# A change to a kernel

A Trainium2 kernel in raw Bass. Each change is traced through the code before it is run; then its result is given, and at the end why.

## The inputs

From the reference program:

~~~python
D_MODEL = 1024
BATCH = 1
SEQ = 256
DEPTH = 1
D_PLE = 256
RWKV_WIDTH = D_MODEL // 2
RWKV_HEAD = 64
RWKV_HEADS = RWKV_WIDTH // RWKV_HEAD
DECAY_LORA = 64
AAA_LORA = 64
GATE_LORA = 128
GN_EPS = RWKV_HEAD * 1e-5
DIFF_WIDTH = D_MODEL // 2
DIFF_HEADS = 4
DIFF_HEAD_DIM = DIFF_WIDTH // DIFF_HEADS // 2
SUBLN_EPS = 1e-5
Q_BLOCK = 128
D_FF = 4 * D_MODEL
NORM_EPS = 1e-6
RWKV_COLS = 3 * RWKV_WIDTH + DECAY_LORA + AAA_LORA + GATE_LORA
ATTN_COLS = 3 * DIFF_WIDTH
GATE_COLS = 2 * D_MODEL
IN_COLS = RWKV_COLS + ATTN_COLS + GATE_COLS
DEPTH_2 = 2
HEAD_DIM = 64
N_HEADS = D_MODEL // HEAD_DIM
D_MIX = N_HEADS * HEAD_DIM
H_A = N_HEADS // 2
H_B = N_HEADS - H_A
H_C = N_HEADS // 2
H_D = N_HEADS - H_C
D_FF_2 = 256 * ((8 * D_MODEL + 3 * 256 - 1) // (3 * 256))
FFN_RES_WEIGHT = 0.5
MOBA_BLOCK = 256
MOBA_TOPK = 3
MOBA_Q_BLOCK = 64
DILATED_BRANCHES = ((128, 1), (512, 4), (2048, 16))
ROPE_THETA = 10000.0
RMS_EPS = 1e-6
N_EVEN = (DEPTH_2 + 1) // 2
def setup_inputs(seed=0):
    out = dict(first_inputs(seed))
    for name, value in second_inputs(seed + 1).items():
        if name != "x":
            out[name + "_2"] = value
    return out
def setup_inputs(seed=0):
    import zlib
    import numpy as np
    out = dict(_drawn_inputs(seed))
    spreads = {}
    factors = {'rwkv_w2': 8.0,
     'rwkv_a0': 3.825,
     'rwkv_a2': 4.428,
     'rwkv_k_k': 7.146,
     'rwkv_k_a': 3.362,
     'rwkv_lnx_w': 3.559,
     'rwkv_lnx_b': 8.0,
     'lam_k1': 2.771,
     'lam_k2': 4.343,
     'norm_ple_g': 8.0,
     'norm_ffn1_2': 4.858,
     'norm_mix_2': 3.583,
     'g_q_b_2': 8.0,
     'g_k_b_2': 8.0,
     'b_f_2': 3.969,
     'g_q_c_2': 8.0,
     'g_k_c_2': 22.07,
     'g_q_d_2': 24.315,
     'g_k_d_2': 23.197,
     'norm_ffn2_2': 5.701}
    for name, (base, spread) in spreads.items():
        noise = np.random.default_rng([zlib.crc32(name.encode()), seed]).standard_normal(out[name].shape)
        drawn = base * np.exp(spread * noise) if base else spread * noise
        out[name] = jnp.asarray(drawn.astype(out[name].dtype))
    for name, factor in factors.items():
        out[name] = (out[name] * factor).astype(out[name].dtype)
    return out
~~~

## The kernel

This version passes the check below. Parts that the changes do not touch are left out, as marked.

~~~python
import math
from contextlib import ExitStack
import numpy as np
import concourse.bass as bass
from concourse import mybir
F = mybir.dt.float32
R = mybir.dt.float32r
ALU = mybir.AluOpType
ACT = mybir.ActivationFunctionType
AX = mybir.AxisListType
S = 256
D = 1024
EPS = 1e-6
# ... lines 14 to 18 left out
NSPL = 3
PIECE = 2048
FINE = 2
PAIRS = 4
CHUNK = 64
PART_AT = {"Q0": 0, "Q1": 512, "K0": 1024, "K1": 1536, "V0": 2048, "V1": 2560}
# ... lines 25 to 34 left out
    def deep(name, layer, kt, c0, w=1024):
# ... lines 36 to 38 left out
    def into_x(name, layer, kt, turn=0):
# ... lines 40 to 60 left out
    for layer in range(2):
# ... lines 62 to 75 left out
    at, n = {}, 0
    for name, w in COLS:
        at[name] = n
# ... lines 79 to 84 left out
    at, n = {}, 0
    for name, w in CONSTS:
        at[name] = (n, w)
# ... lines 88 to 90 left out
    at, n = const_at()
# ... lines 92 to 130 left out
    at, n = {}, 0
    for name, w in SMALL:
        at[name] = (n, w)
        n += w
    return at, n
class Sig:
    def __init__(self, sem):
        self.sem = sem
        self.n = 0
    def add(self):
        self.n += 1
        return self.n
class Named(Sig):
    def __init__(self, sem):
        Sig.__init__(self, sem)
        self.at = {}
# ... lines 147 to 158 left out
def program(nc, ws, xin, pin, colsin, constin, smallin, rowin, out):
    plan = stream_plan()
    CA, NCOL = col_at()
    KA, NK = const_at()
    SA, NS_ = small_at()
    with ExitStack() as ctx:
        def sem(name):
            return ctx.enter_context(nc.semaphore(name))
# ... lines 167 to 175 left out
        used = Sig(sem("piece_used"))
        full = [sem(f"bank_full{i}") for i in range(8)]
        free = [sem(f"bank_free{i}") for i in range(8)]
        dve_own = sem("dve_own")
        act_own = sem("act_own")
# ... lines 181 to 189 stand in the diff
        rwkv_a = Named(sem("rwkv_act"))
        rwkv_k = Named(sem("rwkv_keys"))
        rwkv_v = Named(sem("rwkv_dve"))
        eye_v = Sig(sem("with_eye"))
        diff_a = Sig(sem("diff_act"))
        diff_v = Sig(sem("diff_dve"))
        gate_a = Sig(sem("gate_act"))
        merge_v = Sig(sem("merge_dve"))
        merge_a = Sig(sem("merge_act"))
        half_a = Sig(sem("half_act"))
        ff_v = Sig(sem("ff_dve"))
        ff_a = Sig(sem("ff_act"))
        ple_a = Sig(sem("ple_act"))
        ple_v = Sig(sem("ple_dve"))
        fin_v = Sig(sem("final_dve"))
        fin_a = Sig(sem("final_act"))
        tab_ready = Sig(sem("rope_tables"))
        qn_a = [Sig(sem(f"qk_act{j}")) for j in range(2)]
        qn_v = [Sig(sem(f"qk_dve{j}")) for j in range(2)]
        fg_a = Sig(sem("forget_act"))
        fg_v = Sig(sem("forget_dve"))
        head_a = Sig(sem("head_act"))
        head_v = Sig(sem("head_dve"))
# ... lines 213 to 224 left out
        X = fixed("X", [128, 2, D])
# ... lines 226 to 230 left out
        st = fixed("st", [128, 352])
# ... lines 232 to 250 left out
        def K(name, rows=128):
# ... lines 252 to 259 left out
        def cK(name, i):
            o, _ = KA[name]
# ... lines 262 to 264 left out
        rstd = [st[:, 4:5], st[:, 5:6]]
# ... lines 266 to 282 left out
        low = ar.here()
# ... lines 284 to 295 left out
        sq = ar([128, 4, S])
# ... lines 297 to 301 left out
        sw2, r2, k2, kk2 = (t.rearrange("p c (b n) -> p c b n", b=2) for t in (sw[:, :, :], rT, kT, kkb[:, :, :]))
# ... lines 303 to 313 left out
        TB = [[c_ar([128, 8, 64]) for _ in range(6)],
# ... lines 315 to 317 left out
        m1 = [TB[blk][4][:, :, :].rearrange("p (c m) n -> p c (m n)", m=2) for blk in range(2)]
        m2 = [TB[blk][5][:, :, :].rearrange("p (c m) n -> p c (m n)", m=2) for blk in range(2)]
# ... lines 320 to 371 left out
        pair = {"h": (HH, HL), "ob": (obH, obL), "oa": (oaH, oaL), "m": (mH, mL), "s": (sH, sL),
                "p": (pH, pL), "a": (aH, aL), "am": (amH, amL)}
        script = []
# ... lines 375 to 386 left out
        def emit(kind, **fields):
            for eng in [k for k in fields if k in due]:
                cur[0] = max(cur[0], due[eng]) + fields.pop(eng)
                due[eng] = cur[0]
                cur[0] += HANDOVER
            fields["kind"] = kind
            script.append(fields)
            return fields
        def take(scratch=False):
# ... lines 396 to 462 left out
        def cols_step(i, j, u, k, nk, src, slot, needs, wide=False):
# ... lines 464 to 494 left out
        def wide_piece(name, layer, c, needs, begin, evac):
            piece_check(name, layer, 0, c)
            i = next_piece[0]
            yield from split(i)
            sls = []
            for u in range(2):
                yield from room(1)
                sls.append(take())
                for k in range(0, 8, FINE):
                    cols_step(i, 0, u, k, 8, "h", sls[u], needs, True)
                    if k + FINE < 8:
                        yield "pe"
                begin(sls[u], c, u)
                if u == 1:
                    piece_done(i, sls[1])
                    evac(sls[1], c, i + NSPL, sls[0])
# ... lines 511 to 522 stand in the diff
                for n, (name, layer, c, begin, evac) in enumerate(jobs):
                    assert plan[i0 + n][:5] == (name, layer, 0, 8, c)
                    for u in range(2):
                        if half == 0:
                            yield from room(1)
                            sls[n, u] = take()
                        for k in range(4 * half, 4 * half + 4, FINE):
                            cols_step(i0 + n, 0, u, k, 8, "h", sls[n, u], needs, True)
                            if k + FINE == 8:
# ... lines 532 to 549 stand in the diff
            if src == "h":
                cur[0] = max(cur[0], h_due[b, kt // 4])
            cur[0] = max(cur[0], lo_due[i])
            emit("rows", pe=3 * 0.227, i=i, b=b, c=cut, k=k, kt=kt, per=per, src=src, slot=slot, opens=opens,
                 closes=closes, uses=uses, need=unmet(need))
        def rows_mat(name, layer, kts, c, width, src, needs, evac, holds=False):
# ... lines 556 to 560 left out
            for n in range(np_):
# ... lines 562 to 564 left out
                for b in range(2):
                    for h in range(nh):
                        closes = n == np_ - 1
                        last = (b, h) == (1, nh - 1)
# ... lines 569 to 584 left out
        def rows_into_x(name, layer, kts, src, needs, evac, nm, have=None, turn=0):
# ... lines 586 to 636 left out
        xt = {(b, h): (x_in[b][h], 16) for b in range(2) for h in range(2)}
        def nothing():
            pass
        class Norm:
# ... lines 641 to 654 left out
            def low(self, b, h):
                self.v[b, h] = h_lo.add()
                emit("n_low", dve=0.7, b=b, h=h, n=self.v[b, h])
                h_due[b, h] = cur[0]
            def stat(self, b, h):
                table = not self.squares and self.table
                if not self.squares:
# ... lines 662 to 674 stand in the diff
                    self.low(0, 0)
                    emit_hi(j)
                    self.first_piece = j
                elif (b, h) == (0, 1):
                    self.part(1, 0)
                    self.low(1, 0)
                    self.stat(0, 0)
                elif (b, h) == (1, 1):
# ... lines 683 to 686 left out
                    self.low(0, 1)
                    self.last_piece = j
            def finish(self, rows=True):
                def a():
# ... lines 691 to 697 stand in the diff
                        self.diag()
                    emit_hi(self.last_piece)
                    emit_lo(self.last_piece)
                return [a, b, nothing, nothing, nothing, self.rows] if rows else [a, b]
            def diag(self):
                self.at_diag = diag_ready.add()
                emit("n_diag", dve=0.6, v=self.rstd)
            def rows(self):
                sl = take()
                emit("n_rows", pe=0.5, dve=0.45, slot=sl, v_diag=self.at_diag)
                give(sl)
                self.done = True
            def h_needs(self, k, b=None):
                return (h_lo.sem, self.v[1 if b is None else b, k // 4])
        class FinalNorm(Norm):
            def __init__(self, gname):
                Norm.__init__(self, gname)
                f = CA["final_norm_g"]
                emit("f_gain", a=self.g, b=cols[:, f:f + 8], v=fin_v.add())
# ... lines 717 to 726 left out
            def follow(self, b, h, j):
# ... lines 728 to 736 left out
                elif (b, h) == (1, 1):
# ... lines 738 to 741 left out
                    self.low(0, 1)
            def finish(self):
                def a():
                    self.part(1, 1)
                    self.stat(0, 1)
                    emit_hi(self.last_piece)
                    self.gain(0, 0)
                    self.low(1, 1)
# ... lines 750 to 775 stand in the diff
            cur[0] = 0.0
            for _ in gen:
                cur[0] = 0.0
        def weave(tracks, fill, pool=(), depth=0):
# ... lines 780 to 782 left out
            def begin(gen, filler=False, pooled=False, serves=False, lead=0.0):
# ... lines 784 to 797 left out
            while pool or not all(x["serves"] for x in live):
# ... lines 799 to 824 left out
                elif x["eng"] is None:
                    x["eng"] = "pe"
                    x["stuck"] = len(script) == n
            weaving[0] = False
# ... lines 829 to 835 stand in the diff
        nm.low(0, 0)
        nm.low(1, 0)
# ... lines 838 to 841 left out
        nm.low(0, 1)
        nm.low(1, 1)
        emit_hi(1)
        nm.stat(0, 0)
        nm.stat(1, 0)
# ... lines 847 to 853 stand in the diff
        emit_lo(2)
        emit("shift_prep")
# ... lines 856 to 961 left out
        def rwkv_block(blk):
# ... lines 963 to 965 left out
            def score(l, r, outs, over=None):
                yield "pe"
                yield from room(2)
                sls = [take(), take()]
# ... lines 970 to 976 left out
            def prods(*jobs):
                sls = []
# ... lines 979 to 1007 left out
            last = at_[5]
# ... lines 1009 to 1022 left out
        def rwkv_chain():
            old = None
            for blk in range(2):
# ... lines 1026 to 1028 left out
                for q in range(2):
                    w = state["own", blk]
                    if old:
                        yield "pe"
                        yield from room(2)
                        sls = [take(), take()]
# ... lines 1035 to 1060 left out
        def rwkv_out(blk):
# ... lines 1062 to 1073 left out
            sls = [take(), take()]
# ... lines 1075 to 1112 left out
        def gates():
            while ("gn_root", 1) not in state or "d_root" not in state or ("gB", 1) not in state:
                yield None
            for g in "BA":
                for half in range(2):
                    yield "act"
                    emit("gate_sig", act=1.1 + 1.3 * (gate_a.n == 0), g=g, half=half, slot=state["g" + g, half],
                         table=gate_a.n == 0, v=gate_a.add())
# ... lines 1121 to 1247 left out
        for c in range(0, 1024, 512):
            straight(cols_piece("w_proj_a", 0, c, "oa", lambda k: (rwkv_v.sem, max(rwkv_v.at["oal0"], rwkv_v.at["oal1"])), pa))
        emit("x_again", v=merge_v.n)
# ... lines 1251 to 1257 stand in the diff
        r_at = {}
        def relu_half(sl, c, u):
            r_at[c, u] = second_half("relu", sl, c, u, f_at.get(c // 128 - 4))
        def relu(sl, c, nxt, other):
            n = c // 128
            emit("relu", slot=sl, other=other, n=n, halves=(r_at[c, 0], r_at[c, 1]), v_r=ff_v.add(), v_hi=ff_a.add(), v=ff_v.add())
# ... lines 1264 to 1266 left out
        spread(wide_two([("w_ff1", 0, 0, relu_half, relu), ("w_ff1", 0, 256, relu_half, relu)], nm.h_needs), nm.finish())
        for c in range(512, 4096, 256):
            straight(wide_piece("w_ff1", 0, c, nm.h_needs, relu_half, relu))
        emit("p_split", v_hi=ple_a.add(), v=ple_v.add())
        p_v = ple_v.n
        plo_at = {}
# ... lines 1273 to 1279 stand in the diff
            emit("ple_gate", slot=sl, b=b, h=h, rstd=gate_nm.rstd, plo=plo_at[b, h], x=xt[b, h], v=ple_v.add())
            xt[b, h] = (ple_v.sem, ple_v.n)
        gate_nm = nm
        nm = FinalNorm("norm_ffn1_2")
        straight(rows_into_x("w_ple_gate", 0, 8, "h", gate_nm.h_needs, ple_gate, nm))
        def swiglu(n, layer, nm, nxt_nm):
            at_ = {}
            sig = {}
            halves = {}
            def gate_half(sl, c, u):
                halves["gate", c, u] = second_half("gate", sl, c, u, at_.get(c // 128 - 4))
            def up_half(sl, c, u):
                halves["up", c, u] = second_half("up", sl, c, u, at_.get(c // 128 - 4))
            def gate(sl, c, nxt, other):
# ... lines 1294 to 1296 left out
            def up(sl, c, nxt, other):
                m = c // 128
                emit("up", slot=sl, other=other, halves=(halves["up", c, 0], halves["up", c, 1]), j=(c // 256) % 2, m=m, sig=sig[c], v_u=ff_v.add(), v_hi=ff_a.add(), v=ff_v.add(),
# ... lines 1300 to 1302 left out
                    next_split["lo"] = nxt + 1
                    lo_due[nxt] = cur[0]
# ... lines 1305 to 1315 stand in the diff
            wn = ("w_in_ab_2", "w_in_cd_2")[layer]
            q_at, k_at, v_at, m_at = {}, {}, {}, {}
            todo = []
            over = set()
            def finish():
                for _ in range(2):
                    yield "pe"
                for f in nm.finish():
                    if f is not nothing:
                        f()
                        yield "pe"
# ... lines 1327 to 1354 left out
            def normed(part):
# ... lines 1356 to 1361 left out
                def evac(sl, b, h):
                    slots.append(sl)
                    if b == 1:
                        todo.append((slots, qk_, g, gs, n0, 0.125 if qk_ == "Q" else 1.0))
# ... lines 1366 to 1383 left out
            def vv(half):
                def evac(sl, b, h):
                    emit("vv", act=0.7, slot=sl, b=b, h=half, rstd=nm.rstd)
                    if b == 1:
                        v_at[half] = (free[sl.b], sl.n)
                return evac
            def turned(qk_, c0, scale, at):
                def evac(sl, c, nxt):
                    n = (c - c0) // 128
                    emit("qk_a", dve=0.75, slot=sl, qk=qk_, n=n, scale=scale)
                    at[n] = at[n + 1] = (free[sl.b], sl.n)
                    if nxt:
                        emit_lo(nxt)
# ... lines 1397 to 1399 left out
            def projections():
                for part in PARTS[layer]:
                    if part[0] == "V":
                        yield from rows_mat(wn, 0, 8, PART_AT[part], 512, "h", nm.h_needs, vv(int(part[1])))
                    elif layer == 0 and part[1] == "0":
                        while not nm.done:
                            yield None
                        c0, scale, at = PART_AT[part], 0.125 if part == "Q0" else 1.0, q_at if part == "Q0" else k_at
# ... lines 1408 to 1489 left out
            tracks = [finish(), norms(0, count), norms(1, count)]
            if layer == 1:
                tracks.append(forget())
# ... lines 1493 to 1502 stand in the diff
        def tensor_program(e):
            def claim(sl):
                if sl.n > 1:
                    e.wait_ge(free[sl.b], sl.n - 1)
            def read_out(sl):
                e.wait_ge(free[sl.b], sl.n)
            def half(n):
# ... lines 1510 to 1517 left out
            for s in script:
# ... lines 1519 to 1683 left out
                elif kind == "solve":
# ... lines 1685 to 1687 left out
                    m, src, rows = TB[s["blk"]][s["m"]], TB[s["blk"]][s["src"]], half(s["q"])
# ... lines 1689 to 1692 left out
                elif kind == "state":
# ... lines 1694 to 1696 left out
                    blk, rows = s["blk"], half(s["q"])
# ... lines 1698 to 1791 left out
                elif kind == "sb_z":
# ... lines 1793 to 1797 left out
                    for c0, k0, q0, q1 in ((0, 0, 0, 256), (256, 128, 128, 256)):
                        for p, z in enumerate(s["slots"]):
                            rows = slice(64 * p, 64 * p + 64)
# ... lines 1801 to 1812 left out
                elif kind == "soft":
# ... lines 1814 to 1820 left out
                    for q, (a0, a1) in enumerate(((0, 128), (128, 384))):
                        for p, z in enumerate(s["slots"]):
                            rows = slice(64 * p, 64 * p + 64)
# ... lines 1824 to 1853 left out
        def scalar_program(e):
            own = [0]
            def ready(sl):
                e.wait_ge(full[sl.b], sl.f)
            def read_out(sl):
                e.wait_ge(free[sl.b], sl.n)
            def after_own():
                own[0] += 1
                e.wait_ge(act_own, own[0])
            for s in script:
                kind = s["kind"]
                sl = s.get("slot")
                if kind == "hi":
# ... lines 1867 to 1870 left out
                    e.copy(hi[j % NSPL][:, :], raw[j % NRAW][:, :]).then_inc(hi_ready, 1)
# ... lines 1872 to 1875 left out
                elif kind == "n_stat":
# ... lines 1877 to 1882 left out
                    if s["v"] > 1:
                        e.wait_ge(x_squared.sem, s["v"] - 1)
                    if s["scaled"]:
                        e.wait_ge(fin_a.sem, s["scaled"])
# ... lines 1887 to 1898 stand in the diff
                    e.wait_ge(fin_v.sem, s["v"])
                    if s["v_a"] > 1:
                        e.wait_ge(fin_a.sem, s["v_a"] - 1)
# ... lines 1902 to 1917 stand in the diff
                        e.activation(X[:, b, :], X[:, b, :], ACT.Copy, scale=st[:, 164 + b:165 + b]).then_inc(fin_a.sem, 1)
                elif kind == "shift_old":
                    read_out(sl)
                    c, u_ = s["c"] // 128, ub[s["i"]]
                    e.activation(C[:, c, :], u_[:, 0, 1:S + 1], ACT.Copy, scale=st[:, 128 + c:129 + c])
                    e.activation(C[:, c + 1, :], u_[:, 1, 1:S + 1], ACT.Copy,
                                 scale=st[:, 129 + c:130 + c]).then_inc(c_part.sem, 1)
# ... lines 1925 to 1939 left out
                elif kind == "mid_exp":
                    e.preload_act_table_set(LN_EXP)
                    e.wait_ge(rwkv_v.sem, rwkv_v.at["mid"])
                    e.activation(emid, mid2, ACT.Exp, scale=-GAMMA).then_inc(rwkv_a.sem, 1)
                elif kind == "decay_exp":
                    e.wait_ge(rwkv_v.sem, rwkv_v.at["cx"])
                    e.activation(EP[:, :, :, :], cum[:, :, :, :], ACT.Exp, scale=-GAMMA).then_inc(rwkv_a.sem, 1)
                    e.activation(sw[:, :, :], sw[:, :, :], ACT.Exp, scale=-GAMMA).then_inc(rwkv_a.sem, 1)
                    e.wait_ge(rwkv_a.sem, rwkv_a.at["ep"])
                    e.activation(cum[:, :, :, :], cum[:, :, :, :], ACT.Exp, scale=GAMMA).then_inc(rwkv_a.sem, 1)
# ... lines 1950 to 1958 left out
                elif kind == "kk_root":
                    for x in s["slots"]:
                        read_out(x)
                    e.activation(sq[:, :, :], sq[:, :, :], ACT.Ln, scale=float(2 ** 30)).then_inc(act_own, 1)
                    after_own()
                    e.activation(sq[:, :, :], sq[:, :, :], ACT.Exp, scale=-0.5, bias=lnsh).then_inc(rwkv_k.sem, 1)
# ... lines 1965 to 1984 left out
                elif kind == "solve_out":
                    rows = slice(64 * s["q"], 64 * s["q"] + 64)
# ... lines 1987 to 2043 left out
                    e.wait_ge(rstd_ready.sem, s["rstd"])
# ... lines 2045 to 2060 left out
                    e.copy(half_to[s["to"]][s["j"]][:, s["u"], :], b2(sl)[:, 1, :]).then_inc(half_a.sem, 1)
# ... lines 2062 to 2073 left out
                    e.wait_ge(rstd_ready.sem, s["rstd"])
# ... lines 2075 to 2085 left out
                    e.wait_ge(rstd_ready.sem, s["rstd"])
# ... lines 2087 to 2101 left out
                elif kind == "vv":
                    e.wait_ge(rstd_ready.sem, s["rstd"])
                    ready(sl)
                    e.activation(VV[:, s["b"], 512 * s["h"]:512 * s["h"] + 512], banks[sl.b][:, :], ACT.Copy,
                                 scale=rstd[s["b"]]).then_inc(free[sl.b], 1)
# ... lines 2107 to 2148 left out
        def vector_program(e):
            own = [0]
            def ready(sl):
                e.wait_ge(full[sl.b], sl.f)
            def read_out(sl):
                e.wait_ge(free[sl.b], sl.n)
            def after_own():
                own[0] += 1
                e.wait_ge(dve_own, own[0])
            def newton(y, m, t, to):
                e.tensor_tensor(t, y, y, ALU.mult).then_inc(dve_own, 1)
                after_own()
                e.tensor_tensor(t, t, m, ALU.mult).then_inc(dve_own, 1)
                after_own()
                e.tensor_scalar(t, t, -0.5, 1.5, ALU.mult, ALU.add).then_inc(dve_own, 1)
                after_own()
                return e.tensor_tensor(to, y, t, ALU.mult)
# ... lines 2166 to 2170 left out
            def add_halves(s, to):
                kind, j = s["kind"], s.get("j", s.get("n", 0) // 2 % 2)
                for u, x in enumerate((s["other"], s["slot"])):
                    e.wait_ge(half_a.sem, s["halves"][u])
                    e.tensor_tensor(to[:, u, :], b2(x)[:, 0, :], half_to[kind][j][:, u, :], ALU.add).then_inc(free[x.b], 1)
# ... lines 2176 to 2182 left out
            for s in script:
# ... lines 2184 to 2187 left out
                elif kind == "n_part":
                    b, h, n = s["b"], s["h"], s["n"]
                    g = s["g"][:, 4 * h:4 * h + 4].rearrange("p (k o) -> p k o", o=1)
                    if n > 2:
                        e.wait_ge(h_lo.sem, n - 2)
                    ready(sl)
                    e.tensor_tensor(n4[n % 2], b4(sl), bc(g, 2, 128), ALU.mult).then_inc(free[sl.b], 1)
                elif kind == "n_low":
                    b, h, n = s["b"], s["h"], s["n"]
                    hh = HH[:, 4 * h:4 * h + 4, 128 * b:128 * b + 128]
# ... lines 2198 to 2215 stand in the diff
                    e.tensor_scalar(dg[:, 1, :], ident, rstd[1], None, ALU.mult).then_inc(diag_ready.sem, 1)
                elif kind == "n_rows":
                    ready(sl)
                    e.tensor_copy(RB[:, :], banks[sl.b][:, 0:256]).then_inc(free[sl.b], 1)
                    read_out(sl)
                elif kind == "f_gain":
                    e.tensor_tensor(st[:, 150:158], s["a"], s["b"], ALU.mult).then_inc(fin_v.sem, 1)
                    e.wait_ge(fin_v.sem, s["v"])
                elif kind == "f_scale":
                    o = slice(512 * s["h"], 512 * s["h"] + 512)
                    e.wait_ge(s["turned"][0], s["turned"][1])
# ... lines 2227 to 2262 stand in the diff
                    o_ = CA["rwkv_mu"]
                    kk0, ka0 = CA["rwkv_k_k"], CA["rwkv_k_a"]
# ... lines 2265 to 2269 left out
                    e.tensor_scalar(st[:, 146:150], cols[:, ka0:ka0 + 4], -1.0, 1.0, ALU.mult, ALU.add).then_inc(dve_own, 1)
# ... lines 2271 to 2281 left out
                elif kind == "scan":
# ... lines 2283 to 2288 left out
                    t.then_inc(dve_own, 1)
# ... lines 2290 to 2294 left out
                    e.wait_ge(rwkv_v.sem, rwkv_v.at["cc"])
                    e.tensor_tensor(sw4, cum4, sw4, ALU.subtract).then_inc(rwkv_v.sem, 1)
                elif kind == "kk_max":
                    u = s["u"]
                    ready(sl)
                    e.tensor_scalar(sq[:, 2 * u:2 * u + 2, :], b2(sl), 1e-24, None, ALU.max).then_inc(free[sl.b], 1)
                elif kind == "kk_norm":
                    e.wait_ge(rwkv_k.sem, rwkv_k.at["rn"])
                    e.tensor_tensor(kkb[:, :, :], kkb[:, :, :], sq[:, :, :], ALU.mult).then_inc(rwkv_v.sem, 1)
                elif kind == "alpha_beta":
                    e.wait_ge(rwkv_v.sem, rwkv_v.at["kk"])
                    e.wait_ge(rwkv_a.sem, rwkv_a.at["in"])
                    e.tensor_tensor(AR[:, :, :, 0, :], kk2, sw2, ALU.mult).then_inc(dve_own, 1)
# ... lines 2308 to 2319 left out
                elif kind == "rho":
                    e.wait_ge(c_ready.sem, 5)
                    e.wait_ge(rwkv_a.sem, max(rwkv_a.at["ep"], rwkv_a.at["emid"]))
                    e.tensor_tensor(AR[:, :, :, 1, :], r2, EP[:, :, :, :], ALU.mult).then_inc(rwkv_v.sem, 1)
# ... lines 2324 to 2361 left out
                elif kind == "from_out":
                    rows = slice(64 * s["q"], 64 * s["q"] + 64)
# ... lines 2364 to 2426 left out
                    e.wait_ge(diff_a.sem, s["v_a"])
# ... lines 2428 to 2551 left out
                    e.scalar_tensor_tensor(dst, b2(sl), s["scale"], RB2, ALU.mult, ALU.mult).then_inc(free[sl.b], 1)
# ... lines 2553 to 2556 left out
                    e.wait_ge(qn_a[j].sem, s["v_a"])
# ... lines 2558 to 2561 left out
                elif kind == "qn_scale":
# ... lines 2563 to 2565 left out
                    e.wait_ge(qn_a[j].sem, s["v_a"])
                    newton(sy, ss, sz, sr).then_inc(dve_own, 1)
                    after_own()
                    for b, x in enumerate(s["slots"]):
                        root = sr[:, 8 * b:8 * b + 8].rearrange("p (h o) -> p h o", o=1)
# ... lines 2571 to 2573 left out
                elif kind == "qn_rope":
# ... lines 2575 to 2583 left out
                    else:
                        e.tensor_tensor(z4[:, :, :, 0:32], q4[:, :, :, 32:64], tab(gs[:, :, 0:32]), ALU.mult)
                        e.tensor_tensor(z4[:, :, :, 32:64], q4[:, :, :, 0:32], tab(gs[:, :, 32:64]),
                                        ALU.mult).then_inc(dve_own, 1)
                        after_own()
                        e.tensor_tensor(q4, q4, tab(g[:, :, :]), ALU.mult).then_inc(dve_own, 1)
                        after_own()
                        e.tensor_tensor(q4, q4, z4, ALU.add).then_inc(qn_v[j].sem, 1)
                elif kind == "fg_w":
                    e.wait_ge(fg_a.sem, s["v_a"])
# ... lines 2594 to 2600 left out
                elif kind == "fg_sum":
                    z, x = cf[:, 0, :], cf[:, 1, :]
                    e.wait_ge(fg_a.sem, s["v_a"])
                    e.scalar_tensor_tensor(z, z, 0.0, x, ALU.min, ALU.subtract).then_inc(dve_own, 1)
                    after_own()
                    e.tensor_tensor_scan(x, bc(K("ones128", 8)[:, 0:1], 1, 256), z, 0.0, ALU.mult,
                                         ALU.add).then_inc(dve_own, 1)
                    after_own()
                    e.tensor_scalar(z, x, -1.0, None, ALU.mult).then_inc(fg_v.sem, 1)
                elif kind == "sb_keep":
                    E, ET = Eb[s["i"]], ETb[s["i"]]
                    e.wait_ge(head_a.sem, s["z"])
                    e.scalar_tensor_tensor(E[:, :, :], ET[:, :, :], 0.0, E[:, :, :], ALU.max, ALU.add).then_inc(dve_own, 1)
# ... lines 2614 to 2635 left out
                elif kind == "soft_div":
                    E, sc = Eb[s["i"]], st[:, 48 + 16 * s["i"]:64 + 16 * s["i"]]
                    e.wait_ge(head_a.sem, s["e"])
                    e.reciprocal(sc[:, 12:16], sc[:, 8:12]).then_inc(dve_own, 1)
# ... lines 2640 to 2642 left out
                        t = e.tensor_scalar(E[:, p, 128:384], E[:, p, 128:384], sc[:, 13 + 2 * p:14 + 2 * p], None, ALU.mult)
                    t.then_inc(head_v.sem, 1)
                elif kind == "o_lo":
# ... lines 2646 to 2651 stand in the diff
                    i = j % NRAW
                    e.wait_ge(lo_ready, j + 1)
                    e.dma_start(raw[i][:, :], ws[j + NRAW]).then_inc(raw_in[i], 16)
            e.dma_start(cols[:, :], colsin).then_inc(first_in, 16)
            e.dma_start(ident, constin[:, 0:128]).then_inc(first_in, 16)
            def load_x(b, h):
                o = slice(512 * h, 512 * h + 512)
                e.dma_start(X[:, b, o], xin[:, b, o]).then_inc(x_in[b][h], 16)
            for b in range(2):
                load_x(b, 0)
            for s in script:
# ... lines 2663 to 2685 left out
                elif kind == "store":
                    for n, (from_, v) in enumerate(s["x"]):
                        o = slice(512 * (n % 2), 512 * (n % 2) + 512)
                        e.wait_ge(from_, v)
                        e.dma_start(out[:, n // 2, o], X[:, n // 2, o]).then_inc(out_done, 16)
                    e.wait_ge(out_done, 64)
        block = ctx.enter_context(nc.Block())
        @block.sync
        def _(e):
            sync_program(e)
        @block.scalar
        def _(e):
            scalar_program(e)
# ... lines 2699 to 2704 stand in the diff
def kernel(**inputs):
    import concourse.bacc as bacc
# ... lines 2707 to 2710 left out
    for i, (name, layer, k0, nk, c0, w) in enumerate(plan):
# ... lines 2712 to 2749 left out
~~~

## The check

Each version is built for the chip and then run in the instruction-level simulator with its race detector on. The run must end, and the outputs must be finite and agree with the reference within bounds. A version can fail by a data race, a semaphore race, a deadlock, NaN or inf, wrong values, a read of memory that it has not written, or a refusal by the build. The simulator fills memory that was never written with NaN and refuses most reads of bytes that still belong to an earlier tile. The race detector takes semaphore waits and drains, with what follows from them, as order. Queue order serves between TensorE's matmuls and transposes, except in the row-tile case below; on another engine it does not order a compute instruction's write after an earlier compute instruction's read, whatever the distance. It also counts as data races, when nothing orders them, two engines on one PSUM bank and 32-partition quadrant, reads included; two matmuls from different row tiles of one tiling mode into one bank and quadrant; and two Pool instructions in which different Q7 cores both read or both write the same 16 partitions, the cores being counted from each operand's start partition. A wait on an engine's compute instruction covers its earlier compute instructions. Most reads of SBUF or PSUM bytes last written under another tensor's name are refused, padding included.

## Change 1, to the kernel above

~~~diff
--- before.py
+++ after.py
@@ -181,9 +181,9 @@
         h_hi = Sig(sem("h_hi"))
         h_lo = Sig(sem("h_lo"))
         x_squared = Sig(sem("x_squared"))
-        mean_ready = Sig(sem("mean_ready"))
-        root_ready = Sig(sem("root_ready"))
+        pool_own = sem("pool_own")
         rstd_ready = Sig(sem("rstd_ready"))
+        factors = Sig(sem("token_factors"))
         diag_ready = Sig(sem("diag_ready"))
         c_part = Sig(sem("c_part"))
         c_ready = Sig(sem("c_ready"))
@@ -511,12 +511,12 @@
                     for sl in sls:
                         give(sl)
                 yield "pe"
-        def wide_two(jobs, needs, third=None):
+        def wide_two(jobs, needs, ahead=(), rows=None):
             i0 = next_piece[0]
             sls = {}
             def out(n):
                 evac = jobs[n][4]
-                evac(sls[n, 1], jobs[n][2], 0 if third else i0 + n + NSPL, sls[n, 0])
+                evac(sls[n, 1], jobs[n][2], 0 if ahead else i0 + n + NSPL, sls[n, 0])
                 for u in range(2):
                     give(sls[n, u])
             for half in range(2):
@@ -532,18 +532,24 @@
                                 begin(sls[n, u], c, u)
                                 if u == 1:
                                     piece_done(i0 + n, sls[n, 1])
-                                    if third:
+                                    if ahead:
                                         emit_lo(i0 + n + NSPL)
                             yield "pe"
-                        if (half, n, u) == (1, 1, 0) and not third:
+                        if (half, n, u) == (1, 1, 0) and not ahead:
                             out(0)
-            if third:
-                name, layer, c, begin, evac = third
+            if ahead:
                 late = []
+                name, layer, c, begin, evac = ahead[0]
                 yield from wide_piece(name, layer, c, needs, begin, lambda *args: late.append(args))
+                name, layer, c, begin, up_evac = ahead[1]
+                last = wide_piece(name, layer, c, needs, begin, up_evac)
+                for _ in range(0, 8, FINE):
+                    yield next(last)
+                rows()
                 out(0)
                 out(1)
                 evac(*late[0])
+                yield from last
             else:
                 out(1)
         def rows_part(i, b, h, k, kt, per, cut, src, slot, need, opens, closes, uses):
@@ -662,13 +668,11 @@
                     self.scratch = take(scratch=True)
                 emit("n_stat", act=0.8, b=b, h=h, x=xt[b, h], table=table, slot=self.scratch, v=x_squared.add(), scaled=0)
                 self.squares.append(x_squared.n)
-            def mean(self):
-                self.at_mean = mean_ready.add()
-                emit("n_mean", dve=0.4, sq=self.squares[-1], slot=self.scratch, v=self.at_mean)
+            def root(self):
                 give(self.scratch)
-            def root(self):
                 self.rstd = rstd_ready.add()
-                emit("n_root", act=0.6, dve=0.8, v_mean=self.at_mean, v_root=root_ready.add(), v=self.rstd)
+                emit("n_root", sq=self.squares[-1], slot=self.scratch, v=self.rstd)
+                factors.add()
             def follow(self, b, h, j):
                 if (b, h) == (1, 0):
                     self.part(0, 0)
@@ -691,7 +695,6 @@
                     self.part(1, 1)
                     self.stat(1, 1)
                     self.low(1, 1)
-                    self.mean()
                 def b():
                     self.root()
                     if rows:
@@ -750,26 +753,25 @@
                     self.stat(1, 1)
                     self.gain(1, 0)
                     emit_lo(self.last_piece)
+                def b():
                     self.gain(0, 1)
                     self.gain(1, 1)
-                    emit("f_table")
-                    self.first_root()
-                return [a] + [nothing] * 5 + [self.second_root, self.diag] + [nothing] * 3 + [self.rows, self.move]
-            def first_root(self):
+                    self.roots()
+                    self.diag()
+                return [a] + [nothing] * 5 + [b]
+            def roots(self):
                 give(self.scratch)
-                s = emit("f_root", sq=self.squares[-1], slot=self.scratch, v_a=fin_a.n)
-                s["m1"], s["r1"], s["y1"], s["m2"] = fin_v.add(), fin_a.add(), fin_v.add(), fin_v.add()
-                self.scale, self.second = s["y1"], s["m2"]
-            def second_root(self):
                 self.rstd = rstd_ready.add()
-                emit("f_end", m2=self.second, r2=fin_a.add(), v=self.rstd)
+                self.scale = emit("f_roots", sq=self.squares[-1], slot=self.scratch, v_a=fin_a.n, y1=fin_v.add(),
+                                  v=self.rstd)["y1"]
+                factors.add()
             def move(self):
                 s = emit("f_move", y1=self.scale, x=[fin_a.add() for b in range(2)])
                 for b in range(2):
                     xt[b, 0] = xt[b, 1] = (fin_a.sem, s["x"][b])
         def x_add(factor):
             def evac(sl, b, h):
-                emit("x_add", dve=0.7, slot=sl, b=b, h=h, factor=factor[b], x=xt[b, h])
+                emit("x_add", dve=0.7, slot=sl, b=b, h=h, factor=factor[b], at=factors.n, x=xt[b, h])
                 xt[b, h] = (free[sl.b], sl.n)
             return evac
         def straight(gen):
@@ -829,7 +831,7 @@
             emit_wanted()
         for j in range(NRAW):
             emit("raw", j=j)
-        emit("f_table")
+        emit("table")
         nm = Norm("norm_mix_g", table=False)
         nm.part(0, 0)
         nm.part(1, 0)
@@ -847,7 +849,6 @@
         emit_lo(1)
         nm.stat(0, 1)
         nm.stat(1, 1)
-        nm.mean()
         nm.root()
         nm.diag()
         emit_hi(2)
@@ -1251,7 +1252,7 @@
         for b in range(2):
             for h in range(2):
                 xt[b, h] = (x_in[b][h], 32)
-        nm = Norm("norm_mlp_g")
+        nm = Norm("norm_mlp_g", table=False)
         straight(rows_into_x("w_out", 0, 8, "m", lambda k, b: (merge_v.sem, 2 * (k // 2) + 2), x_add((1.0, 1.0)), nm))
         emit("tail_in", x=xt[0, 0])
         f_at = {}
@@ -1273,7 +1274,7 @@
         def ple(sl, b, h):
             emit("ple", slot=sl, b=b, h=h)
             plo_at[b, h] = sl
-        nm = Norm("norm_ple_g")
+        nm = Norm("norm_ple_g", table=False)
         straight(rows_into_x("w_ff2", 0, 32, "s", lambda k, b: (ff_v.sem, f_at[k]), x_add(by_square), nm))
         spread(rows_mat("w_ple", 0, 2, 0, 1024, "p", lambda k, b: (ple_v.sem, p_v), ple), nm.finish(False))
         def ple_gate(sl, b, h):
@@ -1305,11 +1306,14 @@
             wg, wu = f"ffn{n}_w_gate_2", f"ffn{n}_w_up_2"
             ahead = (n, layer) == (1, 0)
             spread(wide_two([(wg, layer, 0, gate_half, gate), (wu, layer, 0, up_half, up)], nm.h_needs,
-                            (wg, layer, 256, gate_half, gate) if ahead else None), nm.finish())
+                            [(wg, layer, 256, gate_half, gate), (wu, layer, 256, up_half, up)] if ahead else (), nm.rows),
+                   nm.finish())
+            if ahead:
+                nm.move()
             for c in range(256, 2816, 256):
                 if not ahead or c > 256:
                     straight(wide_piece(wg, layer, c, nm.h_needs, gate_half, gate))
-                straight(wide_piece(wu, layer, c, nm.h_needs, up_half, up))
+                    straight(wide_piece(wu, layer, c, nm.h_needs, up_half, up))
             straight(rows_into_x(f"ffn{n}_w_down_2", layer, 22, "a", lambda k, b: (ff_v.sem, at_[k]), x_add(by_half),
                                  nxt_nm))
         def attention(layer, nm, nxt_nm):
@@ -1493,10 +1497,10 @@
             weave(tracks, [projections()], [heads((m + 4 * layer) % 8) for m in range(8)], PAIRS)
             state.pop("forget", None)
         for layer in range(2):
-            n1, n2 = Norm("norm_mix_2", 8 * layer), Norm("norm_ffn2_2", 8 * layer)
+            n1, n2 = Norm("norm_mix_2", 8 * layer), Norm("norm_ffn2_2", 8 * layer, table=False)
             swiglu(1, layer, nm, n1)
             attention(layer, n1, n2)
-            nm = Norm("norm_ffn1_2", 8 * layer + 8) if layer == 0 else None
+            nm = Norm("norm_ffn1_2", 8 * layer + 8, table=False) if layer == 0 else None
             swiglu(2, layer, n2, nm)
         emit("store", x=[xt[b, h] for b in range(2) for h in range(2)])
         assert next_piece[0] == len(plan)
@@ -1887,12 +1891,7 @@
                     i = 2 * b + h
                     e.activation(banks[sl.b][:, :], X[:, b, 512 * h:512 * h + 512], ACT.Square,
                                  accum_out=st[:, i:i + 1]).then_inc(x_squared.sem, 1)
-                elif kind == "n_root":
-                    e.wait_ge(mean_ready.sem, s["v_mean"])
-                    e.activation(st[:, 6:8], st[:, 2:4], ACT.Ln).then_inc(act_own, 1)
-                    after_own()
-                    e.activation(st[:, 6:8], st[:, 6:8], ACT.Exp, scale=-0.5).then_inc(root_ready.sem, 1)
-                elif kind == "f_table":
+                elif kind == "table":
                     e.preload_act_table_set(LN_EXP)
                 elif kind == "f_scale":
                     b, h = s["b"], s["h"]
@@ -1902,16 +1901,6 @@
                     i = 160 + 2 * b + h
                     e.activation(banks[sl.b][:, :], X[:, b, 512 * h:512 * h + 512], ACT.Square,
                                  accum_out=st[:, i:i + 1]).then_inc(fin_a.sem, 1)
-                elif kind == "f_root":
-                    e.wait_ge(fin_v.sem, s["m1"])
-                    e.activation(st[:, 6:8], st[:, 168:170], ACT.Ln).then_inc(act_own, 1)
-                    after_own()
-                    e.activation(st[:, 6:8], st[:, 6:8], ACT.Exp, scale=-0.5).then_inc(fin_a.sem, 1)
-                elif kind == "f_end":
-                    e.wait_ge(fin_v.sem, s["m2"])
-                    e.activation(st[:, 6:8], st[:, 170:172], ACT.Ln).then_inc(act_own, 1)
-                    after_own()
-                    e.activation(st[:, 6:8], st[:, 6:8], ACT.Exp, scale=-0.5).then_inc(fin_a.sem, 1)
                 elif kind == "f_move":
                     e.wait_ge(fin_v.sem, s["y1"])
                     for b in range(2):
@@ -2198,18 +2187,6 @@
                     hl = HL[:, 4 * h:4 * h + 4, 128 * b:128 * b + 128]
                     e.wait_ge(h_hi.sem, n)
                     e.tensor_tensor(hl, n4[n % 2], hh.bitcast(F), ALU.subtract).then_inc(h_lo.sem, 1)
-                elif kind == "n_mean":
-                    s2 = st[:, 0:4].rearrange("p (b h) -> p b h", b=2)
-                    e.wait_ge(x_squared.sem, s["sq"])
-                    e.tensor_reduce(st[:, 10:12], s2, AX.X, ALU.add).then_inc(free[sl.b], 1)
-                    read_out(sl)
-                    e.tensor_scalar(st[:, 2:4], st[:, 10:12], 1.0 / D, EPS, ALU.mult, ALU.add).then_inc(mean_ready.sem, 1)
-                elif kind == "n_root":
-                    e.wait_ge(root_ready.sem, s["v_root"])
-                    newton(st[:, 6:8], st[:, 2:4], st[:, 8:10], st[:, 4:6]).then_inc(rstd_ready.sem, 1)
-                    e.wait_ge(rstd_ready.sem, s["v"])
-                    e.tensor_scalar(st[:, 12:14], st[:, 4:6], 0.5, None, ALU.mult)
-                    e.tensor_tensor(st[:, 14:16], st[:, 4:6], st[:, 4:6], ALU.mult)
                 elif kind == "n_diag":
                     e.wait_ge(rstd_ready.sem, s["v"])
                     e.tensor_scalar(dg[:, 0, :], ident, rstd[0], None, ALU.mult)
@@ -2227,36 +2204,11 @@
                     e.wait_ge(x_squared.sem, s["sq"])
                     e.wait_ge(row_in, 16)
                     e.tensor_tensor(X[:, s["b"], o], X[:, s["b"], o], frow[:, o], ALU.mult).then_inc(fin_v.sem, 1)
-                elif kind == "f_root":
-                    y1, y2, m, n, u = (st[:, i:i + 2] for i in (164, 166, 168, 170, 172))
-                    e.wait_ge(x_squared.sem, s["sq"])
-                    e.tensor_reduce(m, st[:, 0:4].rearrange("p (b h) -> p b h", b=2), AX.X, ALU.add).then_inc(dve_own, 1)
-                    after_own()
-                    e.tensor_scalar(m, m, 1.0 / D, EPS, ALU.mult, ALU.add).then_inc(fin_v.sem, 1)
-                    e.wait_ge(fin_a.sem, s["r1"])
-                    newton(st[:, 6:8], m, u, y1).then_inc(fin_v.sem, 1)
-                    e.wait_ge(fin_a.sem, s["v_a"])
-                    e.tensor_reduce(n, st[:, 160:164].rearrange("p (b h) -> p b h", b=2), AX.X,
-                                    ALU.add).then_inc(free[sl.b], 1)
-                    read_out(sl)
-                    e.tensor_scalar(n, n, 1.0 / D, None, ALU.mult).then_inc(dve_own, 1)
-                    after_own()
-                    for _ in range(2):
-                        e.tensor_tensor(n, n, y1, ALU.mult).then_inc(dve_own, 1)
-                        after_own()
-                    e.tensor_scalar(n, n, EPS, None, ALU.add).then_inc(fin_v.sem, 1)
-                elif kind == "f_end":
-                    y1, y2, n, u = (st[:, i:i + 2] for i in (164, 166, 170, 172))
-                    e.wait_ge(fin_a.sem, s["r2"])
-                    newton(st[:, 6:8], n, u, y2).then_inc(dve_own, 1)
-                    after_own()
-                    e.tensor_tensor(st[:, 4:6], y1, y2, ALU.mult).then_inc(rstd_ready.sem, 1)
-                    e.wait_ge(rstd_ready.sem, s["v"])
-                    e.tensor_scalar(st[:, 12:14], st[:, 4:6], 0.5, None, ALU.mult)
                 elif kind == "x_add":
                     b, h = s["b"], s["h"]
                     xb = X[:, b, 512 * h:512 * h + 512]
                     e.wait_ge(s["x"][0], s["x"][1])
+                    e.wait_ge(factors.sem, s["at"])
                     ready(sl)
                     e.scalar_tensor_tensor(xb, banks[sl.b][:, :], s["factor"], xb, ALU.mult, ALU.add).then_inc(free[sl.b], 1)
                 elif kind == "shift_prep":
@@ -2646,6 +2598,52 @@
                     e.wait_ge(head_a.sem, s["v_hi"])
                     e.tensor_tensor(amL[:, s["m"], :], banks[sl.b][:, 0:256], amH[:, s["m"], :].bitcast(F),
                                     ALU.subtract).then_inc(free[sl.b], 1)
+        def gpsimd_program(e):
+            own = [0]
+            def after_own(t):
+                t.then_inc(pool_own, 1)
+                own[0] += 1
+                e.wait_ge(pool_own, own[0])
+            def rsqrt(m, y, t, to):
+                after_own(e.tensor_scalar(y, m, -0.5, None, ALU.pow))
+                after_own(e.tensor_tensor(t, y, y, ALU.mult))
+                after_own(e.tensor_tensor(t, t, m, ALU.mult))
+                after_own(e.tensor_scalar(t, t, -0.5, 1.5, ALU.mult, ALU.add))
+                return e.tensor_tensor(to, y, t, ALU.mult)
+            def halves(c):
+                s2 = st[:, c:c + 4].rearrange("p (b h) -> p b h", b=2)
+                return s2[:, :, 0], s2[:, :, 1]
+            for s in script:
+                kind = s["kind"]
+                sl = s.get("slot")
+                if kind == "n_root":
+                    m = st[:, 10:12]
+                    e.wait_ge(x_squared.sem, s["sq"])
+                    e.tensor_tensor(m, *halves(0), ALU.add).then_inc(free[sl.b], 1)
+                    e.wait_ge(free[sl.b], sl.n)
+                    after_own(e.tensor_scalar(m, m, 1.0 / D, EPS, ALU.mult, ALU.add))
+                    rsqrt(m, st[:, 6:8], st[:, 8:10], st[:, 4:6]).then_inc(rstd_ready.sem, 1)
+                    e.wait_ge(rstd_ready.sem, s["v"])
+                    e.tensor_scalar(st[:, 12:14], st[:, 4:6], 0.5, None, ALU.mult)
+                    e.tensor_tensor(st[:, 14:16], st[:, 4:6], st[:, 4:6], ALU.mult).then_inc(factors.sem, 1)
+                elif kind == "f_roots":
+                    y1, y2, m, n, u = (st[:, i:i + 2] for i in (164, 166, 168, 170, 172))
+                    e.wait_ge(x_squared.sem, s["sq"])
+                    after_own(e.tensor_tensor(m, *halves(0), ALU.add))
+                    after_own(e.tensor_scalar(m, m, 1.0 / D, EPS, ALU.mult, ALU.add))
+                    rsqrt(m, st[:, 6:8], u, y1).then_inc(fin_v.sem, 1)
+                    e.wait_ge(fin_v.sem, s["y1"])
+                    e.wait_ge(fin_a.sem, s["v_a"])
+                    e.tensor_tensor(n, *halves(160), ALU.add).then_inc(free[sl.b], 1)
+                    e.wait_ge(free[sl.b], sl.n)
+                    after_own(e.tensor_scalar(n, n, 1.0 / D, None, ALU.mult))
+                    for _ in range(2):
+                        after_own(e.tensor_tensor(n, n, y1, ALU.mult))
+                    after_own(e.tensor_scalar(n, n, EPS, None, ALU.add))
+                    after_own(rsqrt(n, st[:, 6:8], u, y2))
+                    e.tensor_tensor(st[:, 4:6], y1, y2, ALU.mult).then_inc(rstd_ready.sem, 1)
+                    e.wait_ge(rstd_ready.sem, s["v"])
+                    e.tensor_scalar(st[:, 12:14], st[:, 4:6], 0.5, None, ALU.mult).then_inc(factors.sem, 1)
         def sync_program(e):
             def next_raw(j):
                 if j + NRAW < len(plan):
@@ -2699,6 +2697,9 @@
         @block.vector
         def _(e):
             vector_program(e)
+        @block.gpsimd
+        def _(e):
+            gpsimd_program(e)
         @block.tensor
         def _(e):
             tensor_program(e)
~~~

### Trace

1. The diff, in order.
- Semaphores: `mean_ready` and `root_ready` go; `pool_own` and `factors` come. The count is unchanged.
- `wide_two`: `third` becomes the pair `ahead` plus a `rows` callback. Four steps of a second extra piece now run before `rows()`.
- `Norm.mean` is folded into `root`; `n_root` becomes one event and `factors` gains a count.
- `FinalNorm.finish`: `gain(0,1)`, `gain(1,1)`, `roots()` and `diag()` move to `b`. `f_root` and `f_end` become `f_roots`; `move` is called later.
- `x_add` carries `at=factors.n`.
- Table flags change, and `f_table` is renamed `table`.
- Scalar: `n_root`, `f_root` and `f_end` are removed. Vector: `n_mean`, `n_root`, `f_root` and `f_end` are removed, and `x_add` waits on `factors`.
- A new `gpsimd_program` computes the roots in columns 4:16 and 164:174 of `st`. It increments `free`, `rstd_ready`, `factors`, `fin_v` and `pool_own`. A gpsimd block is added.

2. Are the Pool operands legal? Every operand is a slice of `st`, declared as `fixed("st", [128, 352])`, next to SBUF tensors such as `X`. No bank is touched: the Pool only increments `free[sl.b]`, a semaphore. The Trainium skill bars GpSimd from PSUM, and nothing here reads it. `halves(0)` gives two [128, 2] views with step 2 that cover columns 0, 2 and 1, 3, so m = (c0+c1, c2+c3), the same sum as the removed reduce. The Trainium skill does not say whether `ALU.pow` is accepted on this engine; the printed lines give no refusal. By value, y = m^-0.5 followed by `y*(1.5-0.5*m*y*y)` is the old Newton step.

3. Does each Pool operation see its predecessor's output? `after_own` increments `pool_own` and waits on the running count after each dependent step: pow gives y, then t=y*y, t*m, and 1.5-0.5t. In `n_root` the first add increments `free[sl.b]` and the Pool waits for `sl.n`. The final multiply increments `rstd_ready` and the Pool waits for `s["v"]` before columns 12:14 and 14:16. All operands span the same 128 partitions, so each core also works on its own rows. Closed.

4. Who reads columns 4:6 and 12:16 before the Pool rewrites them? The Pool first waits `x_squared >= sq`. The ACT square behind that count waits for `xt`, which comes from an `x_add` increment on VectorE, so earlier VectorE reads such as `n_diag` and `x_add` are covered, as are earlier ACT reads such as `vv`. For the write before read, `x_add` waits `factors >= at`. For Norm k, `factors.add()` makes the count k, and the increment sits on the last Pool instruction of the event. The next norm's squares overwrite columns 0:4 only after such an `x_add`, so that rewrite is ordered after the Pool's read too. Closed by `e.wait_ge(factors.sem, s["at"])`.

5. Does the new `wide_two` tail run out of banks? Two jobs hold four slots. The third piece takes two and gives them back before its `gate` event is emitted. In `wide_piece` each u has three yields after k=0, 2, 4 and one at the end of the u loop. So `range(0, 8, FINE)`, 4 nexts, runs exactly u=0 and its `begin` if `split` and `room` do not yield; the bodies of those two are left out. That is one slot, and `rows()` takes one more: 4+2+1+1 = 8. With the scratch returned in `roots()`, 8 banks suffice if `take` prefers the longest free bank. The body of `take` is left out, so the last link is unseen. No failure is shown. `n_rows` on VectorE comes before `out(0)`, which is what readers of `RB` need.

6. What does `fin_v` count now? `f_gain` does `v=fin_v.add()` and increments on VectorE: 1. VectorE `f_scale` ends `ALU.mult).then_inc(fin_v.sem, 1)`, once per gain. The calls are `gain(0,0)`, `gain(1,0)`, `gain(0,1)`, `gain(1,1)`, so with one count for each they take 2, 3, 4, 5. The body of `gain` is left out, but each VectorE `f_scale` makes one increment. Then `roots()` adds y1 = 6. Previously that sixth increment was VectorE's too, in `f_root`, behind the four scales in one queue. Now it is `rsqrt(m, st[:, 6:8], u, y1).then_inc(fin_v.sem, 1)` on the Pool.

7. Is the Pool's increment ordered after VectorE's fourth and fifth? Before it the Pool performs only `e.wait_ge(x_squared.sem, s["sq"])` and its own `pool_own` waits. `sq` is `self.squares[-1]`, the square from `stat(1,1)` on ACT. That square is emitted in `a`, before `gain(1,0)`, `gain(0,1)` and `gain(1,1)`; ACT issues it first, so it cannot wait on their results. `e.wait_ge(fin_a.sem, s["v_a"])`, which would cover every scale, comes after the y1 increment. So y1 can land while `fin_v` is 3 or 4.

8. Who waits on those values? ACT `f_scale` does `e.wait_ge(fin_v.sem, s["v"])` with 4 for (0,1) and 5 for (1,1), then squares `X[:, b, 512h:512h+512]`. Trip (1,1): VectorE has finished f_gain and three scales, value 4; the Pool adds one, value 5. ACT's wait passes while VectorE may still be multiplying `X[:, 1, 512:1024]` by `frow`. The same holds for 4. The wait can be met by two different sets of increments from unordered engines, which is a semaphore race. On a schedule where the Pool is early it is a data race on `X` as well.

9. Could timing hide it? VectorE's last scale needs X[1,1] unchanged until its square is read, so it starts no earlier than the event the Pool waits for. The Pool then has seven short dependent instructions to y1; VectorE has up to three 512-element multiplies. Neither is ordered by a wait, so speed closes nothing. The waits for y1 itself, on Pool and in ACT's `f_move`, ask for 6, the full total, and are sound.

10. The rest of `f_roots`. After y1, the Pool waits for `fin_a`, adds columns 160:164 and frees the scratch bank. The products use y1 after `fin_v >= y1`. `rstd_ready` and `factors` are Pool-only, and `x_squared` is ACT-only. `free` has one release per slot, ordered by the claim of `sl.n - 1`. Only `fin_v` has gained a second, unordered incrementer.

11. Weighing. The bank order of step 5 and pow's legality rest on unseen matter and show no fault. Step 8 follows from printed waits on every schedule: ACT's `fin_v` waits for the last gains can be satisfied by the Pool's increment. The overlap on `X` needs the Pool to be early, so the semaphore race ranks first.

Verdict before the run: it fails with a semaphore race (chance of passing: 10 in 100).

### Result

The version was refused by the build.

~~~text
AssertionError: tensor_scalar on nc.gpsimd: op0=pow and op1=bypass must each be one of bypass, add, subtract, mult, max, min, is_equal, is_gt, is_ge, is_le, is_lt, the Pool engine's TENSOR_SCALAR op set (neuron-cc: NCC_IXCG966 "Instruction engine check failed (Pool)"; a bit-vector op pair is a Vector-engine-only form there, NCC_IBIR766). not_equal and the bit-vector ops run on nc.vector.tensor_scalar; divide, pow, mod and abs_max on neither engine's tensor_scalar
  line 2700, in program: @block.gpsimd
  line 2702, in _: gpsimd_program(e)
  line 2625, in gpsimd_program: rsqrt(m, st[:, 6:8], st[:, 8:10], st[:, 4:6]).then_inc(rstd_ready.sem, 1)
  line 2608, in rsqrt: after_own(e.tensor_scalar(y, m, -0.5, None, ALU.pow))
~~~

## Trying a fix

The message refuses `e.tensor_scalar(y, m, -0.5, None, ALU.pow)` in the new `gpsimd_program`, reached from `n_root`: the Pool's TENSOR_SCALAR set has no pow, and VectorE's form has none either. The change replaced the ScalarE Ln and Exp seed by this line; `f_roots` calls the same helper twice. A repair needs a seed from accepted operations, keeping the roots on the Pool: mult and add on the int32 view form 1597463007 minus half the bits, within 3.5 percent of the root. Newton steps leave about 1.7e-3, 4.5e-6 and 3e-11, so three are needed. The count race of steps 6 to 8 stands behind the refusal: waiting for `v_a` before the y1 increment orders it after all four scales and their squares, which `f_move` overwrites too.

~~~diff
--- before.py
+++ after.py
@@ -2606,8 +2606,12 @@
                 e.wait_ge(pool_own, own[0])
             def rsqrt(m, y, t, to):
-                after_own(e.tensor_scalar(y, m, -0.5, None, ALU.pow))
-                after_own(e.tensor_tensor(t, y, y, ALU.mult))
-                after_own(e.tensor_tensor(t, t, m, ALU.mult))
-                after_own(e.tensor_scalar(t, t, -0.5, 1.5, ALU.mult, ALU.add))
+                after_own(e.tensor_scalar(y.bitcast(mybir.dt.int32), m.bitcast(mybir.dt.int32), -0.5, 1597463007.0,
+                                          ALU.mult, ALU.add))
+                for i in range(3):
+                    after_own(e.tensor_tensor(t, y, y, ALU.mult))
+                    after_own(e.tensor_tensor(t, t, m, ALU.mult))
+                    after_own(e.tensor_scalar(t, t, -0.5, 1.5, ALU.mult, ALU.add))
+                    if i < 2:
+                        after_own(e.tensor_tensor(y, y, t, ALU.mult))
                 return e.tensor_tensor(to, y, t, ALU.mult)
             def halves(c):
@@ -2632,7 +2636,7 @@
                     after_own(e.tensor_tensor(m, *halves(0), ALU.add))
                     after_own(e.tensor_scalar(m, m, 1.0 / D, EPS, ALU.mult, ALU.add))
+                    e.wait_ge(fin_a.sem, s["v_a"])
                     rsqrt(m, st[:, 6:8], u, y1).then_inc(fin_v.sem, 1)
                     e.wait_ge(fin_v.sem, s["y1"])
-                    e.wait_ge(fin_a.sem, s["v_a"])
                     e.tensor_tensor(n, *halves(160), ALU.add).then_inc(free[sl.b], 1)
                     e.wait_ge(free[sl.b], sl.n)
~~~

The seed uses only mult and add, which the message lists, and each Pool step still waits for its predecessor. The earlier `fin_a` wait puts the sixth `fin_v` increment after the five from VectorE; the squares it awaits need nothing from y1, so no cycle arises. The main risk is that the build or simulator handles an int32 view with fractional immediates differently. The bank order in the lengthened `wide_two` also rests on left-out lines. Passing is somewhat likelier than not. Chance of passing: 62 in 100.

The patched version failed with a data race.

~~~text
RaceCondition: Single-core race (core 0)
WRITE(nt1_66) without proper synchronization with prior op READ(nt1_66) which is DVE instruction #8, but this WRITE is only synchronized with DVE instructions through #6.
Prior Instruction I-2940 : DVE TensorTensor wait:S[h_hi]>=3 out=[dt.float32r@h_59_set+3072:[[4096, 128], [256, 4], [1, 128]]] in=[dt.float32@nt1_66_set:[[512, 128], [1, 512]], dt.float32@h_59_set+1024:[[4096, 128], [256, 4], [1, 128]]] op=AluOpType.subtract  update:S[h_lo]++1
[cut]
~~~

### A second try, on top of the first

The first try is past the build's refusal; a race that it hid now shows. The prior read is VectorE's `n_low` with `h_hi` 3, its eighth instruction, taking `nt1_66`; the later write is ordered only through #6. The message is cut, so the writer is unknown. Before change 1 every root gave order: VectorE's `n_mean` came after the `n_low` events and waited for its own `free`, and ScalarE waited for `mean_ready`. The change moved this to the Pool, which in `n_root` waits only for `x_squared`, and those ScalarE squares need not follow `n_low`. This repair restores that order for all readers of the roots: ScalarE, VectorE and Pool wait for the `h_lo` total at each root, and VectorE waits for its own `diag_ready`.

~~~diff
--- before.py
+++ after.py
@@ -672,5 +672,5 @@
                 give(self.scratch)
                 self.rstd = rstd_ready.add()
-                emit("n_root", sq=self.squares[-1], slot=self.scratch, v=self.rstd)
+                emit("n_root", sq=self.squares[-1], slot=self.scratch, lo=h_lo.n, v=self.rstd)
                 factors.add()
             def follow(self, b, h, j):
@@ -705,5 +705,5 @@
             def diag(self):
                 self.at_diag = diag_ready.add()
-                emit("n_diag", dve=0.6, v=self.rstd)
+                emit("n_diag", dve=0.6, v=self.rstd, own=self.at_diag)
             def rows(self):
                 sl = take()
@@ -763,5 +763,5 @@
                 give(self.scratch)
                 self.rstd = rstd_ready.add()
-                self.scale = emit("f_roots", sq=self.squares[-1], slot=self.scratch, v_a=fin_a.n, y1=fin_v.add(),
+                self.scale = emit("f_roots", sq=self.squares[-1], slot=self.scratch, lo=h_lo.n, v_a=fin_a.n, y1=fin_v.add(),
                                   v=self.rstd)["y1"]
                 factors.add()
@@ -1892,4 +1892,6 @@
                     e.activation(banks[sl.b][:, :], X[:, b, 512 * h:512 * h + 512], ACT.Square,
                                  accum_out=st[:, i:i + 1]).then_inc(x_squared.sem, 1)
+                elif kind in ("n_root", "f_roots"):
+                    e.wait_ge(h_lo.sem, s["lo"])
                 elif kind == "table":
                     e.preload_act_table_set(LN_EXP)
@@ -2188,8 +2190,11 @@
                     e.wait_ge(h_hi.sem, n)
                     e.tensor_tensor(hl, n4[n % 2], hh.bitcast(F), ALU.subtract).then_inc(h_lo.sem, 1)
+                elif kind in ("n_root", "f_roots"):
+                    e.wait_ge(h_lo.sem, s["lo"])
                 elif kind == "n_diag":
                     e.wait_ge(rstd_ready.sem, s["v"])
                     e.tensor_scalar(dg[:, 0, :], ident, rstd[0], None, ALU.mult)
                     e.tensor_scalar(dg[:, 1, :], ident, rstd[1], None, ALU.mult).then_inc(diag_ready.sem, 1)
+                    e.wait_ge(diag_ready.sem, s["own"])
                 elif kind == "n_rows":
                     ready(sl)
@@ -2623,4 +2628,5 @@
                 if kind == "n_root":
                     m = st[:, 10:12]
+                    e.wait_ge(h_lo.sem, s["lo"])
                     e.wait_ge(x_squared.sem, s["sq"])
                     e.tensor_tensor(m, *halves(0), ALU.add).then_inc(free[sl.b], 1)
@@ -2633,4 +2639,5 @@
                 elif kind == "f_roots":
                     y1, y2, m, n, u = (st[:, i:i + 2] for i in (164, 166, 168, 170, 172))
+                    e.wait_ge(h_lo.sem, s["lo"])
                     e.wait_ge(x_squared.sem, s["sq"])
                     after_own(e.tensor_tensor(m, *halves(0), ALU.add))
~~~

Every `n_low` counted by the new waits stands earlier in the script, so no cycle is seen, and `h_lo` then covers instruction #8 for whatever follows a root on three engines. Two dangers remain: the unseen writer may sit on an engine that passes none of these waits, and the old VectorE and ScalarE waits may have covered other left-out accesses, such as weight pieces or vectors in `st`. The order of banks in the longer `wide_two` is also still untested. Chance of passing: 60 in 100.

The patched version passed the check.

The pass confirms that the int32 seed builds and keeps values in bounds, and that the added waits order the `nt1_66` accesses; the patched version was not run on a chip. It likely adds more order than needed: the writer's engine was guessed, and none of the ScalarE and Pool waits on `h_lo`, VectorE's wait for its own `diag_ready` and the moved `fin_a` wait was tested alone. ScalarE again waits at each root, where the change had removed its waits. "every root gave order: VectorE's `n_mean`" is too wide: for the final norm `f_root` gave it. That exactly three Newton steps "are needed" was not tested.

## Why change 1 failed

On the Pool engine both ops of a `tensor_scalar` must come from the set that the build's message lists, and pow is outside it. Before the change ScalarE's `ACT.Ln` and `ACT.Exp` supplied the seed of the root and VectorE refined it, so no pow was issued there.

The second run shows another rule. A semaphore wait orders only what precedes the increments that satisfy it. A write over the norm's scratch tensor must therefore follow a wait that covers VectorE's last read of it. The removed vector events very likely gave such a wait by their place, which `x_squared` alone does not carry. This is inferred, since the message is cut and the writer is not shown.

On a chip. The build refuses this version, so no program exists and nothing reaches a chip.

The trace in hindsight. Step 2 went wrong. It met `ALU.pow`, wrote that "the printed lines give no refusal", and went on to the value of the power; step 11 then ranked it as unseen matter that shows no fault. It was assumed that an op which yields the right number is one the Pool's `tensor_scalar` accepts. The printed code gave a warning: the removed path took the root by `ACT.Ln` and `ACT.Exp` on ScalarE, and no printed line of the passing kernel uses `ALU.pow`. A build check also comes before any race, so an open legality question had to outrank step 8.

The race of steps 6 to 8 was never reported by a run, since the first try moved the `fin_a` wait before it could show. Its count holds: `f_gain` and four scales take 1 to 5, and the Pool's unordered increment of `fin_v` takes 6.

Steps 3 and 4 followed only the columns of `st` and `X`. They did not ask which other accesses the removed `n_mean` and root events had ordered, and so missed the race on `nt1_66`. Step 4 also says that the next norm's squares come only after an `x_add` with the count of the norm before. Between `norm_ple_g` and the final norm there is no `x_add`: those squares follow `ple_gate`, which carries `rstd` instead, and the last run reported no race there. The verdict foresaw a failure but named the wrong kind.

To carry over. When a change moves arithmetic to another engine, check each op of every moved instruction, such as `tensor_scalar`, against the op set of that instruction on that engine before tracing semaphores. Then, for each wait that the change removes, list the other accesses that it ordered and find what orders them now.
